# A change to a kernel

A Trainium2 kernel in raw Bass. Each change is traced through the code before it is run; then its result is given, and at the end why.

## The inputs

From the reference program:

~~~python
D_MODEL = 1024
BATCH = 1
SEQ = 1024
DEPTH = 2
DEC_BATCH = 1
DEC_SEQ = 32
PAST_LEN = 256
CHUNK = 64
N_MIXERS = 2
N_HEADS = 16
HEAD_DIM = D_MODEL // N_HEADS
PAST_CHUNKS = 8
REACH = PAST_CHUNKS * CHUNK
BAND = (PAST_CHUNKS + 1) * CHUNK
MAX_REL = 128
N_REL = 2 * MAX_REL + 1
MLP_BLOCK = 128
GMLP_WIDTH = D_MODEL
N_GROUPS = 16
GROUP_DIM = GMLP_WIDTH // N_GROUPS
D_FF = 2816
CONV_W = 3
N_A = (DEPTH + 1) // 2
N_B = DEPTH // 2
EPS = 1e-6
NEG = -1e30
kernel_name = "hybrid_chunk_band_attn_gmlp_convffn_step"
_drawn_inputs = setup_inputs
def setup_inputs(seed: int = 0) -> dict:
    key = jax.random.key(seed)
    ks = jax.random.split(key, 24)
    nrm = lambda k, shp, s: jax.random.normal(k, shp, jnp.float32) * s
    ca = min(REACH, PAST_LEN)
    return {
        "x_prompt": nrm(ks[0], (BATCH, SEQ, D_MODEL), 1.0),
        "x_sample": nrm(ks[1], (DEC_BATCH, DEC_SEQ, D_MODEL), 1.0),
        "cache_a_k": nrm(ks[2], (N_A, DEC_BATCH, ca, N_HEADS, HEAD_DIM), 1.0),
        "cache_a_v": nrm(ks[3], (N_A, DEC_BATCH, ca, N_HEADS, HEAD_DIM), 1.0),
        "state_ffn_conv": nrm(ks[4], (DEPTH, DEC_BATCH, CONV_W - 1, 2 * D_FF), 1.0),
        "ln_mix": 1.0 + nrm(ks[5], (DEPTH, D_MODEL), 0.05),
        "ln_ffn": 1.0 + nrm(ks[6], (DEPTH, D_MODEL), 0.05),
        "ln_final": 1.0 + nrm(ks[7], (D_MODEL,), 0.05),
        "a_w_qkv": nrm(ks[8], (N_A, D_MODEL, 3 * D_MODEL), D_MODEL ** -0.5),
        "a_rel_bias": nrm(ks[9], (N_A, N_HEADS, N_REL), 0.5),
        "a_w_o": nrm(ks[10], (N_A, D_MODEL, D_MODEL), D_MODEL ** -0.5),
        "b_w_in": nrm(ks[11], (N_B, D_MODEL, 2 * GMLP_WIDTH), D_MODEL ** -0.5),
        "b_v_norm": 1.0 + nrm(ks[12], (N_B, GMLP_WIDTH), 0.05),
        "b_w_s": nrm(ks[13], (N_B, N_GROUPS, MLP_BLOCK, MLP_BLOCK), MLP_BLOCK ** -0.5),
        "b_bias_s": 1.0 + nrm(ks[14], (N_B, N_GROUPS, MLP_BLOCK), 0.1),
        "b_w_out": nrm(ks[15], (N_B, GMLP_WIDTH, D_MODEL), GMLP_WIDTH ** -0.5),
        "f_w_up": nrm(ks[16], (DEPTH, D_MODEL, 2 * D_FF), D_MODEL ** -0.5),
        "f_conv_w": nrm(ks[17], (DEPTH, CONV_W, 2 * D_FF), CONV_W ** -0.5),
        "f_conv_b": nrm(ks[18], (DEPTH, 2 * D_FF), 0.02),
        "f_w_down": nrm(ks[19], (DEPTH, D_FF, D_MODEL), D_FF ** -0.5),
    }
def setup_inputs(seed=0):
    import zlib
    import numpy as np
    out = dict(_drawn_inputs(seed))
    spreads = {}
    factors = {'f_conv_b': 2.792}
    for name, (base, spread) in spreads.items():
        noise = np.random.default_rng([zlib.crc32(name.encode()), seed]).standard_normal(out[name].shape)
        drawn = base * np.exp(spread * noise) if base else spread * noise
        out[name] = __import__('jax').numpy.asarray(drawn.astype(out[name].dtype))
    for name, factor in factors.items():
        out[name] = (out[name] * factor).astype(out[name].dtype)
    return out
~~~

## The kernel

This version passes the check below. Parts that the changes do not touch are left out, as marked.

~~~python
from contextlib import ExitStack
import concourse.bass as bass
from concourse import mybir
F32 = mybir.dt.float32
F32R = mybir.dt.float32r
ALU = mybir.AluOpType
ACT = mybir.ActivationFunctionType
AX = mybir.AxisListType
P = 128
BANK = 512
EPS = 1e-6
NEG = -1e30
def build(nc, x_prompt, x_sample, cache_a_k, cache_a_v, state_ffn_conv, ln_mix, ln_ffn, ln_final,
# ... lines 14 to 17 left out
    SEQ, D = x_prompt.shape[1:]
    DEC = x_sample.shape[1]
    DEPTH = ln_mix.shape[0]
    HEADS, HD = cache_a_k.shape[3:]
    PAST = cache_a_k.shape[2]
# ... lines 23 to 27 left out
    KT = D // P
    GAP = 2
    TW = SEQ + DEC
    SMP = SEQ
    AW = TW + 2 * GAP
    CH = [(0, 352), (352, 352), (704, TW - 704)]
    NCH = len(CH)
    CONV_N = [352, 352, TW + GAP - 704]
    NB = SEQ // P
    BLOCKS = [(P * b, P) for b in range(NB)] + [(SMP, DEC)]
    CK = 64
    VAR = 3 * CK
    REV = 2 * P + CK
    PAIRS = HEADS * HD // P
    FT = FF // P
    FIT = FT // 2
    CT = 2 * FT
# ... lines 45 to 48 left out
    def sem(name):
        return ctx.enter_context(nc.semaphore(name))
# ... lines 51 to 55 left out
    rstd = hold("rstd", [P, TW])
    ident = hold("ident", [P, P])
    ones = hold("ones", [P, P])
# ... lines 59 to 63 left out
    psum = ctx.enter_context(nc.psum_tensor("psum", [P, 8, BANK], F32))
    squares = hold("squares", [P, 2, 352])
    total = hold("total", [P, TW])
    rs_col = hold("rs_col", [P, NB + 1])
    def region(*allocs):
# ... lines 69 to 97 stand in the diff
        ("wsT", [P, GROUPS, P], F32), ("bs", [P, KT, P], F32), ("gain_v", [P, D], F32),
# ... lines 99 to 102 left out
    def at_least(engine, semaphore, value):
        if not isinstance(value, int) or value > 0:
            engine.wait_ge(semaphore, value)
# ... lines 106 to 115 left out
    def linear(pe, out, hi, lo, c, norm=None, tiles=range(KT)):
# ... lines 117 to 126 left out
        return psum[:, first_bank:first_bank + 2, :n // 2]
# ... lines 128 to 134 stand in the diff
        added = sem("norm_added")
# ... lines 136 to 144 left out
        def act_tile(self, act, c, d):
            self.x_ready(act, c, d)
            if self.split:
                self.act_hi(act, c, d)
            k = KT * c + d
            at_least(act, self.added, self.sums + k - 1)
            act.activation(squares[:, k % 2, :CH[c][1]], chunk(x[:, d, :], c), ACT.Square).then_inc(self.squared, 1)
# ... lines 152 to 154 left out
        def dve_tile(self, dve, c, d):
            if self.split:
                dve.wait_ge(self.hi, self.tiles + KT * c + d + 1)
                dve.scalar_tensor_tensor(chunk(gx_lo[:, d, :], c), chunk(x[:, d, :], c), self.gain(d),
                                         chunk(gx_hi[:, d, :], c), ALU.mult, ALU.subtract).then_inc(self.lo, 1)
# ... lines 160 to 170 left out
        SPREAD = ((0, SEQ // 2, P, 6), (SEQ // 2, SEQ, P, 7), (SMP, TW, DEC, 6))
# ... lines 172 to 202 left out
        def act_spread(self, act, parts):
            for j in parts:
                a, b, n, bank = self.SPREAD[j]
                act.wait_ge(self.c_spread, 3 * self.nth + j + 1)
                act.activation(rstd[:, a:b], psum[:, bank, :b - a], ACT.Copy).then_inc(self.c_ready, 1)
# ... lines 208 to 213 stand in the diff
    consts = sem("consts")
# ... lines 215 to 219 left out
    LAST_BLOCK = [max(b for b in range(NB + 1) if BLOCKS[b][0] < CH[c][0] + CH[c][1]) for c in range(NCH)]
# ... lines 221 to 250 left out
        for rows, cut in FIRST_COLS[g]:
# ... lines 252 to 254 left out
        for k, (rows, cut) in enumerate(FIRST_COLS[g]):
# ... lines 256 to 258 left out
        for k, (rows, cut) in enumerate(FIRST_COLS[g]):
# ... lines 260 to 271 left out
        mm = pe.matmul(psum[:, 4, :last - a], ones[:, :], total[:, a:last], start=True, stop=True)
# ... lines 273 to 323 left out
        for half in range(2):
# ... lines 325 to 335 left out
        src = psum[:, half + 2 * (b % 2), :].rearrange("p (j n) -> p j n", j=4)[:, :, :n]
# ... lines 337 to 435 left out
    QKV0 = 3
    at_raw = [sem(f"at_raw{i}") for i in range(2)]
    at_hi = sem("at_hi")
    at_lo = sem("at_lo")
# ... lines 440 to 443 left out
    max_done = sem("max_done")
    exp_done = sem("exp_done")
# ... lines 446 to 449 left out
    kv_turned = sem("kv_turned")
    kv_copied = sem("kv_copied")
    pv_done = sem("pv_done")
    o_hi_done = sem("o_hi_done")
    o_out = sem("o_out")
    wo_done = sem("wo_done")
    at_added = sem("at_added")
# ... lines 457 to 465 left out
    v_out = sem("v_out")
    STEPS = NB + 1
    BURST = NCH * KT
    HEAD_ROWS = [slice(0, CK), slice(CK, P)]
    LAST, LAST_PAR = PAIRS - 1, (PAIRS - 1) % 2
    ADDED0 = 3
    def at_pair(t, n):
        return isinstance(t, int) and t == n
# ... lines 474 to 478 left out
    GROUP_BANK = [4, 5, 4]
    def groups_to(s):
        return sum(len(key_groups(j)) for j in range(s))
# ... lines 482 to 486 left out
    def window(s):
        return (P * key_blocks(s)[0], P * len(key_blocks(s))) if s < NB else (0, PAST + DEC)
    def rows_of(s):
        return P if s < NB else DEC
# ... lines 491 to 497 left out
    EXTRAS = {2: ("kc",), 3: ("v", 0, 1, 2, 3), 4: ("v", 4, 5, 6, 7), 5: ("v", 8), 6: ("k", 4, 5, 6, 7), 7: ("k", 8)}
    KV_FIRST, KV_PAIR = len(EXTRAS) - 1, len(EXTRAS)
    def extras_to(s):
        return sum(j < s for j in EXTRAS)
    def scores_of(s, h):
        n = window(s)[1]
# ... lines 504 to 514 stand in the diff
            sp.dma_start(bias[half, par, :, CK * h:CK * h + VAR], src).then_inc(bias_in, 16)
# ... lines 516 to 626 left out
    FIRST_EXTRAS = [EXTRAS[s] for s in (3, 4, 5, 6, 7)]
# ... lines 628 to 634 stand in the diff
        product(pe, psum[:, bank, :CH[c][1]], (w_hi[slot][:, cut], w_lo[slot][:, cut]),
                tuple(chunk(v, c) for v in o_pair), True, True).then_inc(wo_done, 1)
    O_MAIN = (o_hi[:, :], o_lo[:, :])
# ... lines 638 to 653 stand in the diff
            if o in (5, 6):
# ... lines 655 to 662 left out
        def scores(t, par, s):
            if s:
# ... lines 665 to 671 stand in the diff
            if s == NB:
                pe.wait_ge(kv_copied, KV_FIRST + KV_PAIR * t + 1)
# ... lines 674 to 700 left out
        def weigh(t, par, s):
# ... lines 702 to 707 left out
            for g, group in enumerate(key_groups(s)):
                for i, kb in enumerate(group):
                    rows = key_rows(s, kb)
                    for h in range(2):
                        if s == NB and kb < 2:
# ... lines 713 to 737 stand in the diff
            pe.wait_ge(lin_out, STEPS * (t + 1))
# ... lines 739 to 743 left out
            else:
                pe.wait_ge(at_added, ADDED0 - 2 + BURST * t)
            for s in range(STEPS + 2):
# ... lines 747 to 767 stand in the diff
                    pe.wait_ge(lin_out, STEPS * (t + 1) + s)
                    pe.wait_ge(at_lo, QKV0 + 4 * t + u + 1)
# ... lines 770 to 773 left out
                if s in EXTRAS and (not late or s == 2):
                    e = EXTRAS[s]
                    pe.wait_ge(o_out, 1 + STEPS * t + s - 1)
                    pe.wait_ge(kv_copied, base + extras_to(s))
# ... lines 778 to 784 stand in the diff
        pair(LAST - 1, 0)
        pair(LAST, LAST_PAR)
    def attention_act(act, norm):
# ... lines 788 to 796 left out
        def copy(t, s, groups):
            m = rows_of(s)
            for g in groups:
# ... lines 800 to 813 stand in the diff
                act.activation(dst, scores_of(s, h), ACT.Exp, bias=neg_max[:m, h:h + 1],
                               accum_out=row_sum[:m, h:h + 1]).then_inc(exp_done, 1)
        def pair(t, par):
            base = KV_FIRST + KV_PAIR * t
            late = at_pair(t, LAST)
            for s in range(STEPS + 2):
# ... lines 820 to 822 left out
                if s >= 2:
                    start, n = BLOCKS[s - 2]
                    act.wait_ge(pv_done, 2 * (STEPS * t + s - 1))
                    act.activation((O_LAST if late else O_MAIN)[0][:, start:start + n], psum[:, 6, :n], ACT.Copy)\
                        .then_inc(o_hi_done, 1)
# ... lines 828 to 833 stand in the diff
# ... lines 834 to 843 left out
                if s in EXTRAS and (not late or s == 2):
                    act.wait_ge(kv_turned, base + extras_to(s) + 1)
                    if s == 3:
                        act.wait_ge(v_out, 32 * (t + 1))
# ... lines 848 to 862 stand in the diff
        qkv_out(dve, *FIRST[o], 6 + o % 2, 0)
    def qkv_out(dve, u, c, bank, par):
        start, n = CH[c]
        src, r = psum[:, bank, :n], rstd[:, start:start + n]
# ... lines 867 to 871 left out
    def attention_dve(dve, norm):
# ... lines 873 to 880 left out
        def maxima(t, par, s):
# ... lines 882 to 889 left out
            else:
                m = min(n, 2 * P)
                part, b = psum[:, 0:4:2, n - m:n], bias[:, par, :, 2 * P - m:]
            dve.tensor_tensor(part, part, b, ALU.add).then_inc(biased, 1)
# ... lines 894 to 901 stand in the diff
            dve.tensor_tensor(o_pair[1][:, start:start + n], psum[:, 6, :n], o_pair[0][:, start:start + n],
                              ALU.subtract).then_inc(o_out, 1)
        def scale(t, s):
            m, n = rows_of(s), window(s)[1]
            dve.wait_ge(exp_done, 2 * STEPS * t + 2 * (s + 1))
            dve.reciprocal(row_inv[:m, :], row_sum[:m, :]).then_inc(inv_done, 1)
            dve.wait_ge(inv_done, STEPS * t + s + 1)
# ... lines 909 to 914 stand in the diff
            if n == 0:
                dve.wait_ge(at_added, ADDED0 + BURST * t)
            dve.tensor_tensor(chunk(x[:, d, :], c), chunk(x[:, d, :], c), psum[:, bank, :CH[c][1]], ALU.add)\
                .then_inc(at_added, 1)
        def pair(t, par):
            late = at_pair(t, LAST)
            for s in range(STEPS + 2):
# ... lines 922 to 929 stand in the diff
                    Unit(t, par, 4).dve(dve)
                if s >= 2:
# ... lines 932 to 960 stand in the diff
    WEIGHTS = 6
    class Ffn:
# ... lines 963 to 966 left out
        w_lo = sem("ffn_w_lo")
        up = sem("ffn_up")
        down = sem("ffn_down")
        free = sem("ffn_free")
        added = sem("ffn_added")
        affine = sem("ffn_affine")
        conv1 = sem("ffn_conv1")
        conv = sem("ffn_conv")
        silu = sem("ffn_silu")
        prod = sem("ffn_prod")
        h_hi = sem("ffn_h_hi")
        h_lo = sem("ffn_h_lo")
        edge = sem("ffn_edge")
        cur = sem("ffn_cur")
# ... lines 981 to 983 left out
        tails_row = sem("ffn_tails_row")
# ... lines 985 to 992 stand in the diff
            return f_w_down[self.layer, bass.ds(2 * P * it, 2 * P), :].rearrange("(i p) n -> p i n", p=P)
        def sp_first(self, sp):
            sp.dma_start(raw0[:, :].rearrange("p (k n) -> p k n", k=KT), self.up_src(0, 0)).then_inc(self.gate_in, 16)
        def sp(self, sp, region_free, next_load):
            region_free(sp)
            sp.dma_start(raw1[:, :].rearrange("p (k n) -> p k n", k=KT), self.up_src(1, 0)).then_inc(self.value_in, 16)
            def iteration(it, last):
                done = self.done + it
                sp.wait_ge(self.w_lo, WEIGHTS * done + 3)
                stand(sp)
                sp.dma_start(raw0[:, :].rearrange("p (i n) -> p i n", i=2), self.down_src(it)).then_inc(self.down_in, 16)
                if not last:
                    sp.wait_ge(self.w_lo, WEIGHTS * done + 4)
                    stand(sp)
                    sp.dma_start(raw1[:, :].rearrange("p (k n) -> p k n", k=KT), self.up_src(1, it + 1))\
                        .then_inc(self.value_in, 16)
                    sp.wait_ge(self.w_lo, WEIGHTS * done + 6)
                    stand(sp)
                    sp.dma_start(raw0[:, :].rearrange("p (k n) -> p k n", k=KT), self.up_src(0, it + 1))\
                        .then_inc(self.gate_in, 16)
            iteration(0, False)
            with sp.Fori(1, FIT - 1) as it:
                iteration(it, False)
            iteration(FIT - 1, True)
            next_load(sp)
            sp.wait_ge(self.tails_row, 2 * self.layer + 2)
            for i, dst in enumerate((new_conv_prompt, new_conv_sample)):
                sp.dma_start(dst[self.layer, 0].rearrange("j (t p) -> (j t) p", p=P), tails_row[:2 * CT, i, :])\
                    .then_inc(self.tails_out, 16)
# ... lines 1022 to 1028 left out
        def split(self, act, dve, it, u):
            slot, done = self.slot_of(u), self.done + it
            count = WEIGHTS * done + u + 1
            shape = (lambda w: w[:, :]) if u >= 4 else (lambda w: w[:, :].rearrange("p (k n) -> p k n", k=KT))
            if act is not None:
                act.wait_ge((self.gate_in, self.value_in, self.gate_in, self.value_in, self.down_in, self.down_in)[u],
                            16 * (done + 1))
                if u >= 4:
                    pass
                elif u >= 2:
                    act.wait_ge(self.up, UP * done + NCH * (u - 1))
                else:
                    at_least(act, self.up, UP * done - UP + NCH * (u + 3))
                act.activation(shape(f_hi[slot]), self.raw_of(u), ACT.Copy).then_inc(self.w_hi, 1)
            else:
                dve.wait_ge(self.w_hi, count)
                dve.tensor_tensor(shape(f_lo[slot]), self.raw_of(u), shape(f_hi[slot]), ALU.subtract)\
                    .then_inc(self.w_lo, 1)
        SPLITS = {3: 2, 6: 3, 7: 4, 8: 5}
        NEXT_SPLITS = {2: 0, 7: 1}
        def pe(self, pe, banks_free, beside=lambda e, n: None):
# ... lines 1050 to 1058 stand in the diff
                        else:
                            self.norm_in.pe_spread(pe, ((0, 1), (2,))[stage - 1])
# ... lines 1061 to 1095 left out
        def pieces(self, c):
            start, n = CH[c]
# ... lines 1098 to 1129 stand in the diff
                    if c == NCH - 1:
# ... lines 1131 to 1142 stand in the diff
                                   scale=cur[:, 2, g, i:i + 1], bias=cur[:, 3, g, i:i + 1]).then_inc(self.affine, 1)
                    k = 2 * NCH * done + NCH * i + c
# ... lines 1145 to 1151 stand in the diff
                        if not last:
# ... lines 1153 to 1163 left out
            for i in range(2):
                act.wait_ge(self.tails_turned, 2 * self.layer + 2)
# ... lines 1166 to 1201 stand in the diff
                    dve.scalar_tensor_tensor(t, a_buf[g][:, start + 1:start + 1 + m], cur[:, 1, g, i:i + 1], t,
                                             ALU.mult, ALU.add).then_inc(self.conv1, 1)
# ... lines 1204 to 1206 left out
                    if g == 1:
# ... lines 1208 to 1210 left out
                        for a, b, at in self.pieces(c):
                            cut = slice(at - GAP, at - GAP + b - a)
                            mm = dve.tensor_tensor(prod[:, k_par(c, i), a - start:b - start],
                                                   conv_t[:, o % 2, cut.start - start:cut.stop - start],
                                                   s_gate[:, cut], ALU.mult)
# ... lines 1216 to 1222 stand in the diff
                    if n in self.NEXT_SPLITS:
# ... lines 1224 to 1241 left out
        def pool(self, pool, region_free):
# ... lines 1243 to 1246 left out
            for t in (a_gate, a_val):
# ... lines 1248 to 1253 stand in the diff
                    pool.tensor_copy(cur[:, :, g, :], taps[self.layer][:, :, bass.ds(FT * g + 2 * it, 2)])\
# ... lines 1255 to 1258 left out
                stand(pool)
# ... lines 1260 to 1269 stand in the diff
                                         a_buf[g][:, col:col + 2].rearrange("p (j o) -> p j o", o=1))\
# ... lines 1271 to 1305 left out
    HALF = CK
# ... lines 1307 to 1370 left out
        def outputs(i, wait, norm=None):
# ... lines 1372 to 1528 left out
        sums = psum[:, 7, :2 * (NB + 1)].rearrange("p (b i) -> p b i", i=2)
        for rows, cut in ((slice(0, P), slice(0, NB)), (slice(0, DEC), slice(NB, NB + 1))):
            dve.tensor_scalar(rc_v[rows, cut], sums[rows, cut, 0], 1.0 / D, EPS, ALU.mult, ALU.add).then_inc(v_mean, 1)
        for k, (rows, cut) in enumerate(((slice(0, P), slice(0, NB)), (slice(0, DEC), slice(NB, NB + 1)))):
# ... lines 1533 to 1636 left out
    fg_in = sem("fg_in")
# ... lines 1638 to 1667 left out
        for k, (rows, cut) in enumerate(Y_GROUPS[group][1]):
# ... lines 1669 to 1672 left out
        sums = psum[:, 7, :2 * (NB + 1)].rearrange("p (b i) -> p b i", i=2)
        for rows, cut in Y_GROUPS[group][1]:
# ... lines 1675 to 1677 left out
        for k, (rows, cut) in enumerate(Y_GROUPS[group][1]):
# ... lines 1679 to 1727 left out
    def attention_over(engine):
# ... lines 1729 to 1737 stand in the diff
        engine.wait_ge(ffn[0].added, DOWN * FIT)
# ... lines 1739 to 1742 left out
    ffn = []
# ... lines 1744 to 1751 left out
    def _(sp):
        input_sp(sp)
# ... lines 1754 to 1760 stand in the diff
        ffn[1].sp(sp, gmlp_over, final_sp_first)
# ... lines 1762 to 1823 left out
    (b, seq, d), (db, dec, _) = inputs["x_prompt"].shape, inputs["x_sample"].shape
    n_a, _, past, heads, hd = inputs["cache_a_k"].shape
# ... lines 1826 to 1836 left out
~~~

## The check

Each version is built for the chip and then run in the instruction-level simulator with its race detector on. The run must end, and the outputs must be finite and agree with the reference within bounds. A version can fail by a data race, a semaphore race, a deadlock, NaN or inf, wrong values, a read of memory that it has not written, or a refusal by the build. The simulator fills memory that was never written with NaN and refuses most reads of bytes that still belong to an earlier tile.

## Change 1, to the kernel above

~~~diff
--- before.py
+++ after.py
@@ -69,29 +69,32 @@
         with ExitStack() as local:
             return [local.enter_context(nc.sbuf_tensor(*a)) for a in allocs]
     xin, par_rows = region(("xin", [P, NB + 1, D], F32), ("par_rows", [P, 7, P], F32))
-    (q1, kT1, v0, v1, pA0, pB0, pA1, pB1, pT, o_hi, o_lo, q0, kT0, kc, vc, kcT, stage, bias, rel_tab, rel_rev,
+    (q1, kT1, v1, pA0, pB0, pA1, pB1, pT, o_hi, o_lo, v0, stage, q0, kT0, kc, vc, kcT, bias, rel_tab, rel_rev,
      kout, neg_max, row_sum, row_inv) = region(
-        ("q1", [P, SEQ + P], F32), ("kT1", [P, TW], F32), ("v0", [P, NB + 1, P], F32), ("v1", [P, NB + 1, P], F32),
+        ("q1", [P, SEQ + P], F32), ("kT1", [P, TW], F32), ("v1", [P, NB + 1, P], F32),
         ("pA0", [P, 5 * P], F32), ("pB0", [P, 5 * P], F32), ("pA1", [P, 5 * P], F32), ("pB1", [P, 5 * P], F32),
-        ("pT", [P, 3, 4 * P], F32), ("o_hi", [P, TW], F32R), ("o_lo", [P, TW], F32R),
+        ("pT", [P, 5 * 2 * P], F32), ("o_hi", [P, TW], F32R), ("o_lo", [P, TW], F32R),
+        ("v0", [P, NB + 1, P], F32), ("stage", [P, TW], F32),
         ("q0", [P, SEQ + P], F32), ("kT0", [P, TW], F32), ("kc", [P, 2, P], F32), ("vc", [P, 2, P], F32),
-        ("kcT", [P, PAST], F32), ("stage", [P, TW], F32), ("bias", [P, 2, 2, 2 * P], F32),
+        ("kcT", [P, PAST], F32), ("bias", [P, 2, 2, 2 * P], F32),
         ("rel_tab", [HEADS, NREL], F32), ("rel_rev", [HEADS, REV], F32),
         ("kout", [P, 5, P], F32), ("neg_max", [P, 2], F32), ("row_sum", [P, 2], F32), ("row_inv", [P, 2], F32))
     q_tok, kT, v_tok = [q0, q1], [kT0, kT1], [v0, v1]
     probs = [(pA0, pB0), (pA1, pB1)]
-    _, o_hi_last, o_lo_last = region(("below_q0", [P, SEQ + P + 3 * TW + 2 * (NB + 1) * P + 4 * 5 * P + 3 * 4 * P], F32),
+    _, o_hi_last, o_lo_last = region(("below_q0", [P, SEQ + P + 4 * TW + 2 * (NB + 1) * P + 6 * 5 * P], F32),
                                      ("o_hi_last", [P, TW], F32R), ("o_lo_last", [P, TW], F32R))
-    (raw1, w_hi2, w_hi3, w_lo2, w_lo3, a_gate, a_val, s_gate, h_hiA, h_hiB, h_loA, h_loB,
+    (w_hi2, w_hi3, w_lo2, w_lo3, a_gate, a_val, s_gate, h_hiA, h_hiB, raw1, h_loA, h_loB,
      conv_t, prod, cur, tails, tails_row) = region(
-        ("raw1", [P, 2048], F32), ("w_hi2", [P, 1024], F32R), ("w_hi3", [P, 1024], F32R),
+        ("w_hi2", [P, 1024], F32R), ("w_hi3", [P, 1024], F32R),
         ("w_lo2", [P, 1024], F32R), ("w_lo3", [P, 1024], F32R),
         ("a_gate", [P, AW], F32), ("a_val", [P, AW], F32), ("s_gate", [P, TW + GAP], F32),
-        ("h_hiA", [P, TW], F32R), ("h_hiB", [P, TW], F32R), ("h_loA", [P, TW], F32R), ("h_loB", [P, TW], F32R),
+        ("h_hiA", [P, TW], F32R), ("h_hiB", [P, TW], F32R), ("raw1", [P, 2048], F32),
+        ("h_loA", [P, TW], F32R), ("h_loB", [P, TW], F32R),
         ("conv_t", [P, 2, 354], F32), ("prod", [P, 2, 352], F32), ("cur", [P, 6, 2, 2], F32),
         ("tails", [P, 4, CT], F32), ("tails_row", [P, 2, P], F32))
     a_buf, h_hi, h_lo = [a_gate, a_val], [h_hiA, h_hiB], [h_loA, h_loB]
-    final_g, y2 = region(("final_g", [P, D], F32), ("y2", [P, D], F32))
+    _, final_g, y2 = region(("below_raw1", [P, 4096 + 2 * AW + TW + GAP + 2 * TW], F32),
+                            ("final_g", [P, D], F32), ("y2", [P, D], F32))
     y_tile = [raw0[:, :D], raw0[:, D:], y2[:, :]]
     vT, vt0, vt1, wsT, bs, gain_v, gm_t, rc_v = region(
         ("vT", [P, KT, TW], F32), ("vt0", [P, KT, 2, P], F32), ("vt1", [P, KT, 2, P], F32),
@@ -128,7 +131,7 @@
     class Norm:
         def __init__(self, index, which, x_ready, split=True):
             self.which, self.x_ready, self.split = which, x_ready, split
-            self.tiles, self.sums, self.nth = KT * NCH * index, KT * NCH * (index - 1), index - 1
+            self.tiles, self.sums, self.nth = KT * NCH * index, KT * NCH * (index - 1), index - 2
         hi = sem("norm_hi")
         lo = sem("norm_lo")
         squared = sem("norm_squared")
@@ -208,6 +211,54 @@
         def rstd_wait(self, engine, c):
             parts = max(j for j, (a, b, _, _) in enumerate(self.SPREAD) if a < CH[c][0] + CH[c][1])
             engine.wait_ge(self.c_ready, 3 * self.nth + parts + 1)
+    nb_sum = sem("nb_sum")
+    nb_mean = sem("nb_mean")
+    nb_root = sem("nb_root")
+    nb_inv = sem("nb_inv")
+    nb_diag = sem("nb_diag")
+    nb_spread = sem("nb_spread")
+    nb_ready = sem("nb_ready")
+    NB_HALF = NB // 2
+    NB_BLOCKS = [range(NB_HALF), range(NB_HALF, NB + 1)]
+    NB_COLS = [[(slice(0, P), slice(0, NB_HALF))],
+               [(slice(0, P), slice(NB_HALF, NB)), (slice(0, DEC), slice(NB, NB + 1))]]
+    NB_AT = [0, 1, 3]
+    def nb_columns(pe, g):
+        pe.wait_ge(Norm.added, KT * (NCH - 1 + g))
+        for b in NB_BLOCKS[g]:
+            start, n = BLOCKS[b]
+            mm = pe.matmul(psum[:n, 7, 2 * b:2 * b + 2], total[:, start:start + n], ones[:, 0:2], start=True, stop=True)
+        mm.then_inc(nb_sum, 1)
+    def nb_inverse(dve, g):
+        dve.wait_ge(nb_sum, g + 1)
+        sums = psum[:, 7, :2 * (NB + 1)].rearrange("p (b i) -> p b i", i=2)
+        for rows, cut in NB_COLS[g]:
+            dve.tensor_scalar(rs_col[rows, cut], sums[rows, cut, 0], 1.0 / D, EPS, ALU.mult, ALU.add)\
+                .then_inc(nb_mean, 1)
+        for k, (rows, cut) in enumerate(NB_COLS[g]):
+            dve.wait_ge(nb_root, NB_AT[g] + k + 1)
+            dve.reciprocal(rs_col[rows, cut], rs_col[rows, cut]).then_inc(nb_inv, 1)
+        dve.wait_ge(nb_inv, NB_AT[g + 1])
+        for b in NB_BLOCKS[g]:
+            start, n = BLOCKS[b]
+            op = dve.tensor_scalar(total[:n, start:start + n], ident[:n, :n], rs_col[:n, b:b + 1], None, ALU.mult)
+        op.then_inc(nb_diag, 1)
+    def nb_roots(act, g):
+        for k, (rows, cut) in enumerate(NB_COLS[g]):
+            act.wait_ge(nb_mean, NB_AT[g + 1])
+            act.activation(rs_col[rows, cut], rs_col[rows, cut], ACT.Sqrt).then_inc(nb_root, 1)
+    def nb_spreads(pe, parts):
+        for j in parts:
+            a, b, n, bank = Norm.SPREAD[j]
+            pe.wait_ge(nb_diag, min(j, 1) + 1)
+            if j == 2:
+                pe.wait_ge(nb_ready, 1)
+            pe.matmul(psum[:, bank, :b - a], ones[:n, :], total[:n, a:b], start=True, stop=True).then_inc(nb_spread, 1)
+    def nb_rstd(act, parts):
+        for j in parts:
+            a, b, n, bank = Norm.SPREAD[j]
+            act.wait_ge(nb_spread, j + 1)
+            act.activation(rstd[:, a:b], psum[:, bank, :b - a], ACT.Copy).then_inc(nb_ready, 1)
     x_in = [sem(f"x_in{b}") for b in range(NB + 1)]
     gains_in = sem("gains_in")
     par_in = sem("par_in")
@@ -504,11 +555,6 @@
         if n > BANK:
             return psum[:, 2 * h:2 * h + 2, :n // 2]
         return psum[:rows_of(s), 2 * h, :n]
-    def both_scores(s):
-        n = window(s)[1]
-        if n > BANK:
-            return psum[:, :4, :n // 2].rearrange("p (h i) n -> p h i n", h=2)
-        return psum[:rows_of(s), 0:4:2, :n]
     def load_bias(sp, t, par):
         for h, half in enumerate(HEAD_ROWS):
             src = bass.AP(bias_scratch.tensor, 2 * CK * REV * t + P - 1, [[REV - 1, CK], [CK * REV, 2], [1, VAR]])
@@ -628,7 +674,7 @@
     def first_extra(pe, n):
         at_least(pe, kv_copied, n - 1)
         extra_pe(pe, FIRST_EXTRAS[n], 0, 4 + n % 2)
-    def wo_tile(pe, n, t, out, bank, o_pair):
+    def wo_tile(pe, n, t, bank, o_pair):
         c, d = divmod(n, KT)
         slot = (QKV0 + 3) % 2 if not at_pair(t, LAST) else QKV0 % 2
         cut = slice(P * d, P * (d + 1))
@@ -638,16 +684,19 @@
     O_LAST = (o_hi_last[:, :], o_lo_last[:, :])
     WO_BANK = [0, 2, 1, 3]
     EARLY_WO = KT + KT // 2
-    LATE_WO = [4, 4, 4, 4, 2, 2, 2, 2, 0]
-    LATE_RING = 16
-    def late_bank(n):
-        return (7, 3)[n % 2] if n < LATE_RING else 7
-    def late_free(n):
-        return n - 1 if n < LATE_RING else n
+    LATE_WO = [(3, 3), (3, 3), (3, 3), (3, 3), (0, 0), (1, 2), (1, 2), (0, 2), (1, 2), (3, 2), (0, 8)]
+    assert sum(map(sum, LATE_WO)) == 2 * BURST
     def late_tiles(s, part):
-        first = sum(LATE_WO[:s])
-        half = (LATE_WO[s] + 1) // 2
-        return range(first, first + half) if part == 0 else range(first + half, first + LATE_WO[s])
+        first = sum(map(sum, LATE_WO[:s])) + (LATE_WO[s][0] if part else 0)
+        return range(first, first + LATE_WO[s][part])
+    LATE_BANK = {}
+    for late_s in range(STEPS + 2):
+        for late_m in list(late_tiles(late_s, 0)) + list(late_tiles(late_s, 1)):
+            LATE_BANK[late_m] = (7, 3)[late_m % 2] if late_s < 4 else 7 if late_s < STEPS else late_m % 4
+    def late_free(m):
+        return max([j for j in range(m) if LATE_BANK[j] == LATE_BANK[m]], default=-1) + 1
+    NORM_TILES = {6: range(0, 2), 7: range(2, 4), 8: range(4, 6), 9: range(6, 10)}
+    LAST_NORM = 10
     def attention_pe(pe):
         for o in range(5, STEPS):
             first_pe(pe, o)
@@ -665,7 +714,7 @@
                 pe.wait_ge(exp_done, 2 * STEPS * t + 2 * s)
             if s == 4:
                 if at_pair(t, LAST):
-                    pe.wait_ge(at_added, ADDED0 + BURST * (LAST - 1) + LATE_RING)
+                    pe.wait_ge(at_added, ADDED0 + BURST * LAST)
                 else:
                     pe.wait_ge(at_added, ADDED0 + BURST * t)
             first, n = window(s)
@@ -713,25 +762,29 @@
                             v = vc[:, kb, HEAD_ROWS[h]]
                         else:
                             v = v_tok[par][:rows, kb if s < NB else NB, HEAD_ROWS[h]]
-                        mm = pe.matmul(psum[HEAD_ROWS[h], 6, :m], v, pT[:rows, g, P * (2 * i + h):P * (2 * i + h) + m],
+                        mm = pe.matmul(psum[HEAD_ROWS[h], 6, :m], v, pT[:rows, P * (4 * g + 2 * i + h):P * (4 * g + 2 * i + h) + m],
                                        start=(kb == blocks[0]), stop=(kb == blocks[-1]))
                         if kb == blocks[-1]:
                             mm.then_inc(pv_done, 1)
-        def late_wo(t, s, part):
-            for n in late_tiles(s, part):
-                at_least(pe, at_added, ADDED0 + BURST * (LAST - 1) + late_free(n))
-                wo_tile(pe, n, LAST - 1, None, late_bank(n), O_MAIN)
+        def late_wo(s, part):
+            for m in late_tiles(s, part):
+                t, n = LAST - 1 + m // BURST, m % BURST
+                at_least(pe, at_added, ADDED0 + BURST * (LAST - 1) + late_free(m))
+                if m == BURST:
+                    pe.wait_ge(at_lo, QKV0 + 4 * LAST + 1)
+                if m >= BURST and n % KT == 0:
+                    pe.wait_ge(o_out, 1 + STEPS * LAST + LAST_BLOCK[n // KT] + 1)
+                wo_tile(pe, n, t, LATE_BANK[m], O_LAST if m >= BURST else O_MAIN)
         def wo_tiles(t, first, end):
-            o_pair = O_LAST if at_pair(t, LAST) else O_MAIN
             for n in range(first, end):
                 if n % KT == 0:
                     pe.wait_ge(o_out, 1 + STEPS * t + LAST_BLOCK[n // KT] + 1)
                 if n == 0:
-                    pe.wait_ge(at_lo, QKV0 + 4 * t + (4 if not at_pair(t, LAST) else 1))
+                    pe.wait_ge(at_lo, QKV0 + 4 * t + 4)
                     pe.wait_ge(exp_done, 2 * STEPS * (t + 1))
                 if n >= 4:
                     pe.wait_ge(at_added, ADDED0 + BURST * t + n - 3)
-                wo_tile(pe, n, t, None, WO_BANK[n % 4] if not at_pair(t, LAST) else n % 4, o_pair)
+                wo_tile(pe, n, t, WO_BANK[n % 4], O_MAIN)
         def pair(t, par):
             base = KV_FIRST + KV_PAIR * t
             late = at_pair(t, LAST)
@@ -747,21 +800,24 @@
                 if s < STEPS:
                     scores(t, par, s)
                     if late and s < 4:
-                        late_wo(t, s, 0)
+                        late_wo(s, 0)
                 if s >= 2:
                     weigh(t, par, s - 2)
-                if s == STEPS and not (at_pair(t, LAST - 1)):
+                if s == STEPS and late:
+                    pe.wait_ge(exp_done, 2 * STEPS * PAIRS)
+                    late_wo(s, 0)
+                elif s == STEPS and not at_pair(t, LAST - 1):
                     wo_tiles(t, 0, KT)
                 if 1 <= s <= STEPS:
                     turn(t, s - 1, range(min(2, len(key_groups(s - 1)))))
-                if s == STEPS and not (at_pair(t, LAST - 1)):
+                if s == STEPS and not late and not at_pair(t, LAST - 1):
                     wo_tiles(t, KT, EARLY_WO)
                 third = [2] if 1 <= s <= STEPS and len(key_groups(s - 1)) > 2 else []
-                if late and s < STEPS:
+                if late:
+                    if 4 <= s < STEPS:
+                        late_wo(s, 0)
                     turn(t, s - 1, third)
-                    if s >= 4:
-                        late_wo(t, s, 0)
-                    late_wo(t, s, 1)
+                    late_wo(s, 1)
                 elif s < STEPS:
                     u, c = divmod(s, NCH)
                     slot = (QKV0 + u) % 2
@@ -778,7 +834,7 @@
                     if e[0] == "kc":
                         pe.wait_ge(kc_in, 16 * (t + 1))
                     extra_pe(pe, e, 1 - par, 6)
-            if not (at_pair(t, LAST - 1)):
+            if not late and not at_pair(t, LAST - 1):
                 wo_tiles(t, EARLY_WO, BURST)
         for t in range(LAST - 1):
             pair(t, t % 2)
@@ -800,14 +856,14 @@
                 group = key_groups(s)[g]
                 rows = key_rows(s, group[0])
                 act.wait_ge(t_done, T_PAIR * t + groups_to(s) + g + 1)
-                dst, src = (v[:rows].rearrange("p (i n) -> p i n", n=P)[:, :2 * len(group), :m]
-                            for v in (pT[:, g, :], psum[:, GROUP_BANK[g], :]))
+                dst, src = (v[:rows].rearrange("p (i n) -> p i n", n=P)[:, :, :m]
+                            for v in (pT[:, 4 * P * g:4 * P * g + 2 * P * len(group)],
+                                      psum[:, GROUP_BANK[g], :2 * P * len(group)]))
                 act.activation(dst, src, ACT.Copy).then_inc(t_copied, 1)
         def exps(t, s):
             m, n = rows_of(s), window(s)[1]
             for h in range(2):
-                if h == 0:
-                    act.wait_ge(max_done, STEPS * t + s + 1)
+                act.wait_ge(max_done, 2 * (STEPS * t + s) + h + 1)
                 dst = probs[s % 2][h][:m, :n]
                 if n > BANK:
                     dst = dst.rearrange("p (i n) -> p i n", i=2)
@@ -828,6 +884,9 @@
                 if s == STEPS and not late and not (at_pair(t, LAST - 1)):
                     act.wait_ge(qkv_done, STEPS * (t + 1) + 9)
                     Unit(t, par, 4).act(act)
+                if late and s == STEPS:
+                    for m in NORM_TILES[s]:
+                        norm.act_tile(act, *divmod(m, KT))
                 if 1 <= s <= STEPS:
                     copy(t, s - 1, range(min(2, len(key_groups(s - 1)))))
                 if s < STEPS:
@@ -848,15 +907,22 @@
                     elif s == 6:
                         act.wait_ge(k_out, 32 * (t + 1))
                     extra_act(act, EXTRAS[s], 1 - par, 6)
+                if late and s == 4:
+                    act.wait_ge(wo_done, 1 + BURST * LAST)
+                    ffn[0].split(act, None, 0, 0)
+                if late and s < STEPS:
+                    for m in NORM_TILES.get(s, ()):
+                        norm.act_tile(act, *divmod(m, KT))
         for t in range(LAST - 1):
             pair(t, t % 2)
         pair(LAST - 1, 0)
         pair(LAST, LAST_PAR)
-        ffn[0].split(act, None, 0, 0)
-        for c in range(NCH):
-            for d in range(KT):
-                norm.act_tile(act, c, d)
+        for m in range(LAST_NORM, 2 * KT):
+            norm.act_tile(act, *divmod(m, KT))
         act.wait_ge(wo_done, 1 + BURST * PAIRS)
+        ffn[0].split(act, None, 0, 1)
+        for d in range(KT):
+            norm.act_tile(act, 2, d)
     def first_out(dve, o):
         dve.wait_ge(first_ready, FIRST[o][1] + 1)
         dve.wait_ge(qkv_done, o + 1)
@@ -894,8 +960,9 @@
             if masked(s):
                 dve.memset(psum[HEAD_ROWS[1], 0:4:2, :CK], NEG).then_inc(biased, 1)
             dve.wait_ge(biased, 1 + B_PAIR * t + biases_to(s + 1))
-            dve.tensor_reduce(neg_max[:rows_of(s), :], both_scores(s), AX.XY if n > BANK else AX.X, ALU.max,
-                              negate=True).then_inc(max_done, 1)
+            for h in range(2):
+                dve.tensor_reduce(neg_max[:rows_of(s), h:h + 1], scores_of(s, h), AX.XY if n > BANK else AX.X, ALU.max,
+                                  negate=True).then_inc(max_done, 1)
         def low(t, s, o_pair):
             start, n = BLOCKS[s]
             dve.wait_ge(o_hi_done, STEPS * t + s + 1)
@@ -909,6 +976,9 @@
             for h in range(2):
                 p = probs[s % 2][h][:m, :n]
                 dve.tensor_scalar(p, p, row_inv[:m, h:h + 1], None, ALU.mult).then_inc(p_done, 1)
+        def late_adds(s, part):
+            for m in late_tiles(s, part):
+                add(LAST - 1 + m // BURST, m % BURST, LATE_BANK[m])
         def add(t, n, bank):
             c, d = divmod(n, KT)
             dve.wait_ge(wo_done, 1 + BURST * t + n + 1)
@@ -922,8 +992,7 @@
                 if s < STEPS:
                     maxima(t, par, s)
                     if late and s < 4:
-                        for n in late_tiles(s, 0):
-                            add(LAST - 1, n, late_bank(n))
+                        late_adds(s, 0)
                 if s == 0 and late:
                     Unit(LAST, LAST_PAR, 0).dve(dve)
                 if s == STEPS and not late and not (at_pair(t, LAST - 1)):
@@ -932,29 +1001,40 @@
                     low(t, s - 2, O_LAST if late else O_MAIN)
                 if s < STEPS:
                     if late and s >= 4:
-                        for n in late_tiles(s, 0):
-                            add(LAST - 1, n, late_bank(n))
+                        late_adds(s, 0)
                     if s in (0, 3, 6) and not late:
                         Unit(t, par, s // 3 + 1).dve(dve)
                     scale(t, s)
                     if late:
-                        for n in late_tiles(s, 1):
-                            add(LAST - 1, n, late_bank(n))
+                        late_adds(s, 1)
+                        if s == 5:
+                            ffn[0].split(None, dve, 0, 0)
+                        for m in NORM_TILES.get(s - 1, ()):
+                            norm.dve_tile(dve, *divmod(m, KT))
                     else:
                         dve.wait_ge(qkv_done, STEPS * (t + 1) + s + 1)
                         qkv_out(dve, *divmod(s, NCH), 7, 1 - par)
+                elif late and s == STEPS:
+                    late_adds(s, 0)
+                    late_adds(s, 1)
+                    for m in NORM_TILES[s - 1]:
+                        norm.dve_tile(dve, *divmod(m, KT))
+                elif late:
+                    for m, tile in zip(late_tiles(s, 1), range(NORM_TILES[9][0], LAST_NORM + KT)):
+                        add(LAST, m % BURST, LATE_BANK[m])
+                        norm.dve_tile(dve, *divmod(tile, KT))
                 elif not at_pair(t, LAST - 1):
                     for n in range(EARLY_WO) if s == STEPS else range(EARLY_WO, BURST):
-                        add(t, n, n % 4 if late else WO_BANK[n % 4])
-                        if late and n >= EARLY_WO:
-                            norm.dve_tile(dve, *divmod(n - EARLY_WO, KT))
+                        add(t, n, WO_BANK[n % 4])
         for t in range(LAST - 1):
             pair(t, t % 2)
         pair(LAST - 1, 0)
         pair(LAST, LAST_PAR)
-        ffn[0].split(None, dve, 0, 0)
-        for n in range(EARLY_WO, BURST):
-            norm.dve_tile(dve, *divmod(n, KT))
+        for m in range(NORM_TILES[9][0] + KT, 2 * KT):
+            norm.dve_tile(dve, *divmod(m, KT))
+        ffn[0].split(None, dve, 0, 1)
+        for d in range(KT):
+            norm.dve_tile(dve, 2, d)
     DOWN = NCH * KT
     UP = 4 * NCH
     RING = 6
@@ -985,8 +1065,13 @@
         tails_out = sem("ffn_tails_out")
         def __init__(self, layer, norm_in, norm_out):
             self.layer, self.norm_in, self.norm_out = layer, norm_in, norm_out
-            self.norm_at = ((3, 4, 5), (2, 3, 4))[layer]
+            self.norm_at = (2, 3, 4)
             self.done = FIT * layer
+        def items(self, first):
+            plain = [(u, c) for u in range(4) for c in range(NCH)]
+            if not first or self.layer:
+                return plain
+            return [(u, c) for c in range(NCH) for u in range(2)] + plain[2 * NCH:]
         def up_src(self, value, it):
             return f_w_up[self.layer, :, bass.ds(FF * value + 2 * P * it, 2 * P)].rearrange("(k p) n -> p k n", p=P)
         def down_src(self, it):
@@ -1050,9 +1135,13 @@
             ring = RING
             def iteration(it, first, last):
                 done = self.done + it
-                for o in range(UP):
-                    u, c = divmod(o, NCH)
-                    if first and o in self.norm_at:
+                for o, (u, c) in enumerate(self.items(first)):
+                    if first and self.layer == 0:
+                        if o in (4, 6):
+                            nb_columns(pe, (o - 4) // 2)
+                        elif o in (5, 7):
+                            nb_spreads(pe, ((0,), (1, 2))[(o - 5) // 2])
+                    elif first and o in self.norm_at:
                         stage = self.norm_at.index(o)
                         if stage == 0:
                             self.norm_in.pe_columns(pe)
@@ -1098,32 +1187,35 @@
             whole = [(start, start + n, start + GAP)]
             return whole if c < NCH - 1 else [(start, SEQ, start + GAP), (SMP, TW, SMP + 2 * GAP)]
         def act(self, act, next_split, beside=lambda e, n: None):
-            self.split(act, None, 0, 1)
-            def value_hi(done, o):
-                i, c = o // (2 * NCH), o % NCH
+            if self.layer:
+                self.split(act, None, 0, 1)
+            def value_hi(done, u, c):
+                i = u // 2
                 start, n = CH[c]
                 act.wait_ge(self.prod, 2 * NCH * done + NCH * i + c + 1)
                 act.activation(h_hi[i][:, start:start + n], prod[:, k_par(c, i), :n], ACT.Copy).then_inc(self.h_hi, 1)
             def iteration(it, first, last):
                 done = self.done + it
-                for o in range(UP):
-                    u, c = divmod(o, NCH)
+                items = self.items(first)
+                for o, (u, c) in enumerate(items):
                     g, i = u % 2, u // 2
                     start, n = CH[c]
                     if o in self.SPLITS and not (first and self.SPLITS[o] == 2):
                         self.split(act, None, it, self.SPLITS[o])
-                    if o and (o - 1) // NCH % 2:
-                        value_hi(done, o - 1)
-                    if first and o == 0:
-                        if self.layer == 0:
-                            self.split(act, None, it, 2)
+                    if o and items[o - 1][0] % 2:
+                        value_hi(done, *items[o - 1])
+                    if first and o == 0 and self.layer == 0:
+                        nb_roots(act, 0)
+                        nb_rstd(act, (0,))
+                        act.wait_ge(self.up, 2 * NCH - 1)
+                        self.split(act, None, it, 2)
+                    elif first and o == 2 and self.layer == 0:
+                        nb_roots(act, 1)
+                        nb_rstd(act, (1, 2))
+                    elif first and o == 0:
                         self.norm_in.act_roots(act)
-                        self.norm_in.act_spread(act, (0, 1))
-                        if self.layer == 1:
-                            self.norm_in.act_spread(act, (2,))
-                            self.split(act, None, it, 2)
-                    if first and o == 1 and self.layer == 0:
-                        self.norm_in.act_spread(act, (2,))
+                        self.norm_in.act_spread(act, (0, 1, 2))
+                        self.split(act, None, it, 2)
                     act.wait_ge(self.free, RING + UP * done + o + 1)
                     if c == 0:
                         act.wait_ge(self.cur, 2 * done + 2)
@@ -1131,12 +1223,11 @@
                         act.wait_ge(self.hist, 4 * done + u + 1)
                     po = o - 2
                     if po >= 0 or not first:
-                        pu = (po % UP) // NCH
+                        pu, pc = items[po]
+                        before = 2 * NCH * done + pu // 2 * NCH + pc + 1
                         if pu % 2:
-                            before = 2 * NCH * done + (po % UP) // (2 * NCH) * NCH + po % NCH + 1
                             act.wait_ge(self.prod, before if po >= 0 else before - 2 * NCH)
                         else:
-                            before = 2 * NCH * done + (po % UP) // (2 * NCH) * NCH + po % NCH + 1
                             act.wait_ge(self.silu, before)
                     m = CONV_N[c]
                     act.activation(conv_t[:, o % 2, :m], a_buf[g][:, start + 2:start + 2 + m], ACT.Identity,
@@ -1145,7 +1236,7 @@
                     if g == 0:
                         act.wait_ge(self.conv, UP * done + o + 1)
                         act.activation(s_gate[:, start:start + m], conv_t[:, o % 2, :m], ACT.Silu).then_inc(self.silu, 1)
-                value_hi(done, UP - 1)
+                value_hi(done, *items[-1])
                 for n in range(DOWN):
                     c, d = divmod(n, KT)
                     if n in self.NEXT_SPLITS:
@@ -1166,36 +1257,40 @@
                 act.activation(tails_row[:2 * CT, i, :], psum[:2 * CT, 6, P * i:P * (i + 1)], ACT.Copy)\
                     .then_inc(self.tails_row, 1)
         def dve(self, dve, next_split, beside=lambda e, n: None):
-            self.split(None, dve, 0, 1)
-            def value_lo(done, o):
-                i, c = o // (2 * NCH), o % NCH
+            if self.layer:
+                self.split(None, dve, 0, 1)
+            def value_lo(done, u, c):
+                i = u // 2
                 start, n = CH[c]
                 dve.wait_ge(self.h_hi, 2 * NCH * done + NCH * i + c + 1)
                 dve.tensor_tensor(h_lo[i][:, start:start + n], prod[:, k_par(c, i), :n], h_hi[i][:, start:start + n],
                                   ALU.subtract).then_inc(self.h_lo, 1)
             def iteration(it, first, last):
                 done = self.done + it
-                for o in range(UP):
-                    u, c = divmod(o, NCH)
+                items = self.items(first)
+                for o, (u, c) in enumerate(items):
                     g, i = u % 2, u // 2
                     start, n = CH[c]
-                    if first and o == 0:
-                        if self.layer == 0:
-                            self.split(None, dve, it, 2)
+                    if first and o == 0 and self.layer == 1:
                         self.norm_in.dve_columns(dve)
-                        if self.layer == 1:
-                            self.split(None, dve, it, 2)
-                    if first and u == 0:
+                        self.split(None, dve, it, 2)
+                    if first and self.layer == 0 and o in (0, 2):
+                        nb_inverse(dve, o // 2)
+                    if first and self.layer == 0 and u == 0:
+                        dve.wait_ge(nb_ready, 2 * c + 1 if c < 2 else 3)
+                    elif first and u == 0:
                         self.norm_in.rstd_wait(dve, c)
                     dve.wait_ge(self.up, UP * done + o + 1)
-                    if first and o in (0, NCH):
+                    if first and c == 0 and u < 2:
                         dve.wait_ge(self.edge, 2 * self.layer + 2)
                     for a, b, at in self.pieces(c):
                         mm = dve.tensor_tensor(a_buf[g][:, at:at + b - a], psum[:, o % RING, a - start:b - start],
                                                rstd[:, a:b], ALU.mult)
                     mm.then_inc(self.free, 1)
-                    if o and (o - 1) // NCH % 2:
-                        value_lo(done, o - 1)
+                    if first and o == 0 and self.layer == 0:
+                        self.split(None, dve, it, 2)
+                    if o and items[o - 1][0] % 2:
+                        value_lo(done, *items[o - 1])
                     m = CONV_N[c]
                     t = conv_t[:, o % 2, :m]
                     dve.wait_ge(self.affine, UP * done + o + 1)
@@ -1216,7 +1311,7 @@
                         mm.then_inc(self.prod, 1)
                     if o in self.SPLITS and not (first and self.SPLITS[o] == 2):
                         self.split(None, dve, it, self.SPLITS[o])
-                value_lo(done, UP - 1)
+                value_lo(done, *items[-1])
                 at_least(dve, self.added, DOWN * done)
                 for n in range(DOWN):
                     c, d = divmod(n, KT)
@@ -1248,6 +1343,7 @@
                 pool.memset(t[:, 0:2], 0.0).then_inc(self.edge, 1)
             def iteration(it, first, last):
                 done = self.done + it
+                last_of = [self.items(first).index((u, NCH - 1)) + 1 for u in range(4)]
                 at_least(pool, self.conv, UP * done)
                 stand(pool)
                 for g in range(2):
@@ -1260,10 +1356,10 @@
                 for u in range(4):
                     g, i = u % 2, u // 2
                     if u >= 2:
-                        pool.wait_ge(self.conv, UP * done + NCH * (u - 1))
+                        pool.wait_ge(self.conv, UP * done + last_of[u - 2])
                         stand(pool)
                     pool.tensor_copy(a_buf[g][:, SEQ + GAP:SEQ + 2 * GAP], cur[:, 4:6, g, i]).then_inc(self.hist, 1)
-                    pool.wait_ge(self.free, RING + UP * done + NCH * (u + 1))
+                    pool.wait_ge(self.free, RING + UP * done + last_of[u])
                     stand(pool)
                     for r, col in enumerate((SEQ, AW - 2)):
                         pool.tensor_copy(tails[:, 2 * r:2 * r + 2, bass.ds(FT * g + 2 * it + i, 1)],
@@ -1729,9 +1825,13 @@
         engine.wait_ge(at_added, ADDED0 + BURST * PAIRS)
         engine.wait_ge(k_out, 32 * PAIRS)
         engine.wait_ge(v_out, 32 * PAIRS)
+    def raw1_over(engine):
+        engine.wait_ge(pv_done, 2 * STEPS * LAST)
+        engine.wait_ge(kv_turned, KV_FIRST + KV_PAIR * LAST)
+        engine.wait_ge(v_out, 32 * LAST)
     def w_o_banks_free(pe, o):
         if o < 4:
-            pe.wait_ge(at_added, ADDED0 + BURST * PAIRS - 4 + o + 1)
+            pe.wait_ge(at_added, ADDED0 + BURST * (LAST - 1) + max(m for m in LATE_BANK if LATE_BANK[m] == o) + 1)
         else:
             pe.wait_ge(t_copied, 1 + T_PAIR * PAIRS)
     def ffn0_over(engine):
@@ -1754,7 +1854,7 @@
         attention_sp(sp)
         sp.wait_ge(at_lo, 4 * PAIRS)
         ffn[0].sp_first(sp)
-        ffn[0].sp(sp, attention_over, g_sp_first)
+        ffn[0].sp(sp, raw1_over, g_sp_first)
         g_sp(sp, ffn0_over)
         sp.wait_ge(g_lo, 2 * 3 * SETS)
         ffn[1].sp_first(sp)
~~~

### Trace

1. Hunks in order.
- Regions: `pT` becomes `[P, 5*2*P]`; `v0` and `stage` move to just below `q0`; `raw1` moves behind `h_hiB`; `below_q0` is re-summed and `below_raw1` is added.
- `Norm.nth` becomes `index - 2`. New `nb_*` semaphores and helpers use banks 6 and 7, `total`, `rs_col` and `rstd`.
- `both_scores` goes; `max_done` rises twice a step; `pT` is indexed flat.
- `LATE_WO` becomes pairs covering 48 tiles, with `LATE_BANK`, `late_free` and `NORM_TILES`.
- PE, ACT and DVE take the last output projection, the first norm tiles and split 0 into the last pair; split 1 follows it.
- Ffn: `items` reorders layer 0's first iteration; pool uses `last_of`; SP uses `raw1_over`; `w_o_banks_free` changes.

2. Attention offsets in words: q1 0, kT1 1152, v1 2208, probs 3360, pT 5920, o_hi 7200, o_lo 8256, v0 9312, stage 10464, q0 11520. `below_q0` = 1152 + 4224 + 2304 + 3840 = 11520. `o_hi_last` and `o_lo_last` cover 11520 to 13632, inside q0 and kT0 (ending at 13728). The last pair has parity 1, so both are idle then.

3. Ffn offsets: weights to 4096, a_gate and a_val to 6216, s_gate 7274, h_hiA and h_hiB to 9386, raw1 9386 to 11434. `below_raw1` = 4096 + 2120 + 1058 + 2112 = 9386. Does the early `raw1` load hit live data? It touches only v0 and stage. `raw1_over` waits for `pv_done` 2*STEPS*7, all turned extras of pairs 0 to 6, and `v_out` 32*7. Those are v0's readers and stage's transposes. The late `kc` extra names other buffers. Closed by the three waits.

4. `pT`: groups of at most two blocks occupy 4*P*g onward. For five blocks, g=2 has one block: 1024 to 1280, the exact end. `copy` slices both sides to 2*P*len(group), so shapes match and the read index `P*(4*g+2*i+h)` agrees.

5. `max_done`: exps wait 2*(STEPS*t+s)+h+1. Exp h=0 may read bank 0 (or 0-1) while DVE reduces bank 2 (or 2-3), so there is no shared bank. `biased` is waited for before both reductions, and the columns of `neg_max` are disjoint.

6. `LATE_WO` sums: 24, 0, 3, 3, 2, 3, 5, 8 = 48. m=0..23 fall in steps 0-3, banks 7 and 3. Scores at s=4 need bank 3 and wait at_added ADDED0+24*LAST, all 24 tiles. m=24..34 use bank 7, each waiting for its predecessor's add. m=35..47 use m%4 after `exp_done` 2*STEPS*PAIRS, so no score is live.

7. Is `o_out` reachable? LAST_BLOCK = 2, 5, 8. m=24 at PE step 5 needs low(2), DVE step 4. m=32 at step 8 needs low(5), DVE step 7. m=40 at step 10 part 1 needs low(8), which DVE does before that step's adds, after `weigh(8)` earlier in PE step 10. No cycle.

8. Bank 7 across step 5: m=25 waits for the add of 24 (DVE part 0); m=26 for the add of 25, after `scale(5)`, which needs exps(5). ACT reaches those from `turn` work PE issued before. It runs.

9. Weight slots: split 0 writes slot 0 at ACT step 4 after `wo_done` 1+BURST*LAST, the last reader of pair 6's weights. Split 1 writes slot 1 after 1+BURST*PAIRS. `gate_in` needs SP past `at_lo` 32, which DVE reaches at step 0 of the last pair. What ends `attention_sp` is not printed; a late wait there would block ACT at step 4.

10. Norm tiles: x tile n is m=24+n. ACT step 6 takes 0-1 (added step 5), step 7 takes 2-3 (27 at step 6), step 8 takes 4-5, step 9 takes 6-9 (33 at step 8). The x side is ready each time.

11. `squares` has two slots, and ACT tile k waits `added` >= k-1. At step 9, tile 8 needs seven accumulations, so tile 6. DVE calls `dve_tile` for 6 only at step 10, after `low(8)`, which needs ACT's step 10. If the accumulation sat in `dve_tile`, this would be a cycle; if a Pool routine does it from `squared`, tile 6 is accumulated at once. The printed part of `dve_tile` holds only the `lo` write; what raises `added` is in left-out lines. The printed lines show no cycle, but the point stays open.

12. nb chain. PE order is (0,0),(1,0),(0,1),(1,1),(0,2),(1,2),(2,0). At o=4 `nb_columns(0)` waits added 16, covering columns to 703, and reads 0-511. DVE's inverse(0) waits nb_sum 1; ACT's roots(0) follow nb_mean 1; diag 1 permits spread 0 at o=5 in bank 6. At o=6 columns(1) precede the ring wait. DVE at o=2 waits nb_sum 2, which PE reaches with no more DVE help. Spread 1 and 2 sit at o=7, after unit 2 at o=6. That needs w_lo 3 and one free bank, both supplied by DVE's o=0. No cycle.

13. Banks in that chain: columns(1) write bank 7 after PE waited nb_diag 1, so DVE's first read is over. Spread 1 reuses bank 7 after nb_diag 2. Spread 2 reuses bank 6 after nb_ready 1. `start=True` clears bits, not the earlier data. DVE waits nb_ready 1 for c=0 and 3 for c=1,2, covering 512 and 1056 columns.

14. `nth`: index 1 no longer raises `c_*`, so index 2 starts at 0. That agrees with 3*nth+j+1.

15. Split 2 writes slot 0, `w_hi[0]`. ACT waits `up` 5, so attention's matmuls are finished and u=0 has read its weights. DVE's split follows `w_hi`. The ring's first use waits for max m per bank, 44 to 47.

16. Items and pool: last_of = 5, 6, 9, 12. Could DVE overwrite a_gate's tail at o=8 before Pool saves u=0's? ACT at o=5 waits hist 2, raised after that save, and DVE waits affine 6. Ordered. Silu and prod counts keep the order c=0,1,2, hist counts the order of u, and `po` looks up `items`, whose tail is common to both lists.

17. Weighing. Layout, banks, weights and counts agree. The riskiest new access is the early `raw1` DMA over v0 and stage, closed by `raw1_over`. The likeliest fault is ACT's four-tile burst at step 9, which would deadlock if `added` belongs to DVE. That rests on an unprinted line, so the forecast is a pass.

Verdict before the run: it passes the check (chance of passing: 66 in 100).

### Result

The version failed with a data race.

~~~text
RaceCondition: Single-core race (core 0)
WRITE(h_hiB) without proper synchronization with prior op WRITE(final_g) that updates fg_in to 16, but this WRITE only waited on fg_in >= 0. The prior op is SDMA packets on HWDGE queue of SP (qSPDynamicHW) engines 0,1,2,3,4,5,6,7,8,9,10,11,12,13,14,15 (#147 on engine 0).
Prior Instruction I-337 :  SP DMACopy wait:S[ffn_w_lo]>=130 out=[dt.float32@final_g_set:[[1024, 128], [1, 1024]]] in=[dt.float32@in_ln_final_set:[[0, 128], [1, 1024]]] queue=qSPDynamicHW mode=Copy oob_is_err=True cce_op=AluOpType.bypass single_packet=False ant_dge_precooked=True  update:S[fg_in]+=16
Current Instruction I-3694 : ACT Activation wait:S[ffn_prod]>=132 out=[dt.float32r@h_hiB_set+704:[[1056, 128], [1, 352]]] in=[dt.float32@prod_set+352:[[704, 128], [1, 352]], 0, 1, 0] func=ActivationFunctionType.Copy  update:S[ffn_h_hi]++1
~~~

## Trying a fix

The prior write is the DMA of `final_g`, waiting for `ffn_w_lo>=130`, 6*21+4; the current one is `value_hi`, waiting for `ffn_prod>=132`, 6*21+3+2+1: chunk 2 of `h_hiB`, columns 704 to 1055, in the last iteration. Nothing orders the two, and nothing should: `final_g` is meant to lie in `raw1`, already split. Step 3 adds bare element counts. `a_gate`, `a_val` and `s_gate` hold 4240, 4240 and 4232 bytes; allocations padded to 32 bytes make each 4256. So `raw1` starts at 37600, but the single `below_raw1` of 37544 ends at 37568, inside the last 32 bytes of `h_hiB`. The change's `below_raw1` line set this off. The repair here reproduces every padding; a wait would delay the load. `below_q0` sums multiples of 32 bytes, so it is right.

~~~diff
--- before.py
+++ after.py
@@ -94,5 +94,7 @@
         ("tails", [P, 4, CT], F32), ("tails_row", [P, 2, P], F32))
     a_buf, h_hi, h_lo = [a_gate, a_val], [h_hiA, h_hiB], [h_loA, h_loB]
-    _, final_g, y2 = region(("below_raw1", [P, 4096 + 2 * AW + TW + GAP + 2 * TW], F32),
+    *_, final_g, y2 = region(("below_raw1_w", [P, 4096], F32), ("below_raw1_gate", [P, AW], F32),
+                            ("below_raw1_val", [P, AW], F32), ("below_raw1_s", [P, TW + GAP], F32),
+                            ("below_raw1_hA", [P, TW], F32), ("below_raw1_hB", [P, TW], F32),
                             ("final_g", [P, D], F32), ("y2", [P, D], F32))
     y_tile = [raw0[:, :D], raw0[:, D:], y2[:, :]]
~~~

Allocating placeholders for the same buffers pads them the same way, so `final_g` starts at byte 37600 and `y2` ends at 45792, exactly the span of `raw1`. The wait for 130 covers split 3 of the last iteration, the last reader of `raw1`. The region grows by only 32 bytes and stays below the Ffn region's end. What remains is a fault later in the final stage, in lines mostly left out; the reported race came late, so a pass is likely. Chance of passing: 90 in 100.

The patched version passed the check.

The pass bears out the shifted start: with one placeholder for the four weight tensors, whose 4096 bytes each need no padding to 32, and one for each other buffer, `final_g` and `y2` fall on `raw1`, and the reported race is gone, though the patched version was not run on a chip. It cures the fault, adds no wait and keeps the whole change. The run does not show the padding unit; 32 bytes is inferred, and the placeholders give the same start as `raw1` for any unit that divides 4096 bytes. `below_q0` is still a hand-made sum, right for its present sizes.

## Why change 1 failed

An alias placed by a spacer starts where it should when the padded spacer is as long as the padded tensors that it stands for together; a sum rounded once can fall short when a tensor's size is not a multiple of the unit. Before the change `raw1` and `final_g` both began their regions, so no sum was needed. A chip can be harmed: the shared bytes are written by two unordered writers, so gains or activations can be overwritten before they are read. The code's waits decide this.

The trace in hindsight. Step 3 placed `raw1` and the end of `below_raw1` at the same 9386, assuming tensors are packed without padding. It then examined only the attention side of `raw1` and did not ask what lives beside `final_g` when that is loaded: `h_hiB`, directly below, is still written by `value_hi(done, *items[-1])` after the last split of `raw1`.

Step 17's "Layout, banks, weights and counts agree" repeats the error. Step 2's sum does hold. The early `raw1` load also stays inside `v0` and `stage` with padding to 32 bytes: 37600 to 45792 against 37248 to 46080.

The deadlock that step 11 left open did not occur: the patch changes no wait, and the patched version ran to the end.

To carry over. When an alias is placed by a spacer of summed sizes, redo the sum in bytes with each tensor rounded to the allocator's unit, and check which neighbour is live when the alias is written.
